# A change to a kernel

A Trainium2 kernel in Tile. Each change is traced through the code before it is run; then its result is given, and at the end why.

## The inputs

From the reference program:

~~~python
D_MODEL = 1024
BATCH = 1
SEQ = 256
DEPTH = 2
DEC_BATCH = 1
DEC_SEQ = 512
PAST_LEN = 128
GRID_W = 64
EPS = 1e-6
SSD_HEADS = 16
SSD_HEAD_DIM = 64
SSD_WIDTH = SSD_HEADS * SSD_HEAD_DIM
SSD_GROUPS = 4
SSD_STATE = 128
SSD_CONV = 5
SSD_CHUNK = 128
SSD_CONV_CH = SSD_WIDTH + 2 * SSD_GROUPS * SSD_STATE
DT_MIN = 0.001
DT_MAX = 0.1
GLA_HEADS = 4
GLA_DK = 64
GLA_DV = 128
GLA_QK_WIDTH = GLA_HEADS * GLA_DK
GLA_WIDTH = GLA_HEADS * GLA_DV
GLA_RANK = 16
GLA_TAU = 16.0
GLA_CHUNK = 64
ATT_HEADS = 8
ATT_KV_HEADS = 2
ATT_HEAD_DIM = 64
ATT_WIDTH = ATT_HEADS * ATT_HEAD_DIM
ATT_KV_WIDTH = ATT_KV_HEADS * ATT_HEAD_DIM
ROPE_THETA = 10000.0
ROPE_N_FREQ = ATT_HEAD_DIM // 4
Q_BLOCK = 128
N_BRANCH = 3
D_FF = -(-8 * D_MODEL // (3 * 256)) * 256
IN_SIZES = (SSD_WIDTH, SSD_CONV_CH, 2 * SSD_HEADS,
            GLA_QK_WIDTH, GLA_QK_WIDTH, GLA_WIDTH, GLA_WIDTH, 2 * GLA_RANK,
            ATT_WIDTH, ATT_KV_WIDTH, ATT_KV_WIDTH,
            N_BRANCH * D_MODEL)
~~~

The reference program's inputs, by name, type and shape:

~~~text
x_prompt: float32 [1, 256, 1024]
x_sample: float32 [1, 512, 1024]
w_in: float32 [2, 1024, 8512]
conv_w: float32 [2, 5, 2048]
conv_b: float32 [2, 2048]
ssd_a_log_f: float32 [2, 16]
ssd_a_log_b: float32 [2, 16]
ssd_dt_bias_f: float32 [2, 16]
ssd_dt_bias_b: float32 [2, 16]
ssd_d: float32 [2, 16]
ssd_norm_w: float32 [2, 1024]
gla_w2_f: float32 [2, 16, 256]
gla_b_f: float32 [2, 256]
gla_w2_b: float32 [2, 16, 256]
gla_b_b: float32 [2, 256]
gla_norm_w: float32 [2, 128]
att_q_norm_w: float32 [2, 64]
att_k_norm_w: float32 [2, 64]
w_br_ssd: float32 [2, 1024, 1024]
w_br_gla: float32 [2, 512, 1024]
w_br_attn: float32 [2, 512, 1024]
w_out: float32 [2, 1024, 1024]
norm1_w: float32 [2, 1024]
norm2_w: float32 [2, 1024]
w_ffn_in: float32 [2, 1024, 5632]
w_ffn_out: float32 [2, 2816, 1024]
final_norm_w: float32 [1024]
~~~

## The kernel

This version passes the check below. Parts that the changes do not touch are left out, as marked.

~~~python
import heapq
from contextlib import contextmanager
import numpy as np
import concourse.bass as bass
import concourse.tile as tile
from concourse import mybir
F32 = mybir.dt.float32
F32R = mybir.dt.float32r
I32 = mybir.dt.int32
AF = mybir.ActivationFunctionType
ALU = mybir.AluOpType
AX = mybir.AxisListType
P = 128
D = 1024
L = 2
TA, TB = 256, 512
T = TA + TB
NT = T // P
HT = T // 2
# ... lines 20 to 26 left out
GRID_W = 64
CW = T + 2
# ... lines 29 to 70 left out
class View:
# ... lines 72 to 79 left out
    def __getitem__(self, idx):
# ... lines 81 to 83 left out
        for i, (n, s) in enumerate(self.dims):
            o = 0 if (i == 0 and self.buf.space in "SP") else 1
            x = idx[i] if i < len(idx) else slice(None)
            if isinstance(x, slice):
                a, b, st = x.indices(n)
# ... lines 89 to 93 left out
    def bitcast(self, dt):
        return self._new(self.dims, self.off, dt, ("bitcast", dt))
    def unsqueeze(self, i):
        d = list(self.dims)
        d.insert(i, (1, 0))
        return self._new(d, self.off, self.dtype, ("unsqueeze", i))
    def to_broadcast(self, shape):
        d = [(n, s if m == n else 0) for n, (m, s) in zip(shape, self.dims)]
        return self._new(d, self.off, self.dtype, ("to_broadcast", list(shape)))
    def rearrange(self, pat, **kw):
        lhs, rhs = (self._parse(x) for x in pat.split("->"))
        size, stride = dict(kw), {}
        for names, (n, s) in zip(lhs, self.dims):
            known = 1
            for x in names:
                known *= size.get(x, 1)
            for x in names:
                size.setdefault(x, n // known)
            for x in reversed(names):
                stride[x] = s
                s *= size[x]
        dims = []
        for names in rhs:
            names = [x for x in names if size[x] != 1] or names[:1]
            n, s = 1, stride[names[-1]]
            for x in reversed(names):
                assert stride[x] == s * n, pat
                n *= size[x]
            dims.append((n, s))
        return self._new(dims, self.off, self.dtype, ("rearrange", pat, kw))
# ... lines 124 to 205 left out
        self.phase, self.name, self.space, self.bufs, self.fifo = phase, name, space, bufs, fifo
# ... lines 207 to 219 left out
class Plan:
# ... lines 221 to 226 left out
    def tile(self, phase, shape, dtype, tag, bufs=1, space="S", fifo=True):
        key = (phase, tag)
        if key not in self.tags:
            self.tags[key] = Tag(phase, tag, space, bufs, fifo)
        t = self.tags[key]
        n = 1
        for x in shape[1:]:
            n *= x
        t.size = max(t.size, n)
        b = Buf(self, space, shape, dtype, t)
        t.queue.append(b)
        return b.view()
# ... lines 239 to 251 left out
        deps, bufs = set(), set()
# ... lines 253 to 279 left out
        op.bufs = [b for b in bufs if b.tag is not None]
# ... lines 281 to 450 left out
    def take(self, op):
        new = [b for b in op.bufs if b.slot is None]
# ... lines 453 to 474 left out
            self.homes[space, kind] = (sbuf if space == "S" else psum).tile([P, n], kind, tag=f"base{kind}",
                                                                            name=f"base_{space}_{len(self.homes)}")
# ... lines 477 to 488 left out
        self.plan, self.phase, self.space, self.bufs, self.fifo = plan, phase, space, bufs, fifo
    def tile(self, shape, dtype, tag, name=None, bufs=None):
        return self.plan.tile(self.phase, shape, dtype, tag, bufs or self.bufs, self.space, self.fifo)
class Builder:
# ... lines 493 to 496 left out
        self.pe, self.act, self.dve, self.pool, self.sp = (
            Proxy(self.plan, e) for e in ("tensor", "scalar", "vector", "gpsimd", "sync"))
    def phase(self):
        self.plan.phases += 1
        self.mp = Pool(self.plan, self.plan.phases)
# ... lines 502 to 518 left out
    def gemm_a(self, units, acts, halves=((0, 1),)):
        ws = [self.early.pop(u) if u in self.early else self.wunit(*u) for u in units]
        ps = self.pg.tile([P, 1024], F32, tag="g")
        kt = len(acts)
        for hs, ks in [(hs, ks) for hs in halves for ks in (range(kt - 1), range(kt - 1, kt))]:
            for wi, ais in ((0, (0, 1)), (1, (0,))):
                for k in ks:
                    w = ws[k // 4][wi][:, (k % 4) * P:(k % 4 + 1) * P]
                    for ai in ais:
                        for h in hs:
# ... lines 529 to 553 left out
    def evac_extra(self, i, t, o):
# ... lines 555 to 558 left out
        else:
            d = self.gin[:, t, 64:128].rearrange("p (x c) -> p x c", x=2)
            self.dve.tensor_scalar(out=d[:, :, 16 * (i - 2):16 * (i - 1)],
                                   in0=o.unsqueeze(1).to_broadcast([P, 2, 16]), scalar1=col, scalar2=None,
                                   op0=ALU.mult)
    def split(self, src, pool, taghi, taglo, wcol=None, lo_engine=None):
        hi = pool[0].tile([P, T], F32R, tag=taghi, name=taghi)
        lo = pool[1].tile([P, T], F32R, tag=taglo, name=taglo)
        if wcol is None:
            self.act.activation(hi, src, AF.Copy)
            (lo_engine or self.lo_eng).tensor_tensor(out=lo, in0=src, in1=hi.bitcast(F32), op=ALU.subtract)
        else:
            self.act.activation(hi, src, AF.Copy, scale=wcol)
            self.dve.scalar_tensor_tensor(out=lo, in0=src, scalar=wcol, in1=hi.bitcast(F32),
                                           op0=ALU.mult, op1=ALU.subtract)
        return hi, lo
    def sumsq(self, src, accs, last, eng=None, which=0):
# ... lines 576 to 579 left out
        elif len(accs) <= which:
            accs.append(self.mp.tile([P, T], F32, tag=f"acc{which}"))
            self.act.activation(accs[which], src, AF.Square)
        else:
            sq = self.ev.tile([P, T], F32, tag="eb")
            self.act.activation(sq, src, AF.Square)
            (eng or self.pool).tensor_tensor(out=accs[which], in0=accs[which], in1=sq, op=ALU.add)
    def rstd(self, accs, nat, pool=None, ts=(0, NT)):
        with self.first():
            a, b = ts
            r = (pool or self.cp).tile([P, (b - a) * P], F32, tag="rstd")
            ps = self.pm.tile([P, 512], F32, tag="ma")
            for t in range(a, b):
                for i, acc in enumerate(accs):
                    self.pe.matmul(ps[:, t:t + 1], lhsT=acc[:, t * P:(t + 1) * P], rhs=self.ones[:, 0:1],
                                   start=(i == 0), stop=(i == len(accs) - 1))
            self.act.activation(nat[:, a:b], ps[:, a:b], AF.Sqrt, scale=1.0 / D, bias=self.eps)
            self.dve.reciprocal(out=nat[:, a:b], in_=nat[:, a:b])
            for c in range(a, b, 4):
                e = min(c + 4, b)
                pb = self.pm.tile([P, 512], F32, tag="mb")
                for t in range(c, e):
                    self.pe.matmul(pb[:, (t - c) * P:(t - c + 1) * P], lhsT=nat[:, t:t + 1].to_broadcast([P, P]),
                                   rhs=self.ident, start=True, stop=True)
                self.dve.tensor_copy(r[:, (c - a) * P:(e - a) * P], pb[:, :(e - c) * P])
        return r
    def new_nat(self):
        return self.cp.tile([P, NT], F32, tag="nat", bufs=2)
    def prm(self, c, n=1):
        return self.prms[self.l][:, c:c + n]
    def run(self):
        tc, nc, plan = self.tc, self.nc, self.plan
        with tc.tile_pool(name="dp", bufs=1, space=bass.MemoryType.DRAM) as dp:
            self.dp = dp
            self.cp = self.wp = self.ev = Pool(plan, 0)
# ... lines 615 to 620 left out
                    tc.tile_pool(name="ps", bufs=1, space=bass.MemoryType.PSUM) as ps:
                plan.emit(tc, sb, ps)
    def record(self):
# ... lines 624 to 626 left out
        acc = []
# ... lines 628 to 630 left out
        for k in range(KD):
            with self.first():
# ... lines 633 to 636 left out
                self.sp.dma_start(x, self.a["xT"][k])
                self.x1.append(self.split(x, (self.op, self.op), "op", "op", wcol=self.prm(C_N1 + k)))
            self.sumsq(x, acc, False, (self.pool, self.dve)[k % 2], k % 2)
        self.xsrc = [self.a["xT"][k] for k in range(KD)]
        self.acc = acc
# ... lines 642 to 644 left out
    def consts(self):
        c = self.cp
        self.ident = c.tile([P, P], F32, tag="ident")
        self.sp.dma_start(self.ident, self.a["ident"])
# ... lines 649 to 653 left out
        self.sp.dma_start(self.gdm, self.a["gdm"])
# ... lines 655 to 658 left out
        gmf = self.ev.tile([P, T], F32, tag="ld")
        self.sp.dma_start(gmf[:, :P], self.a["gmb"])
        self.gmb = c.tile([P, P], I32, tag="gmb")
        self.dve.tensor_copy(self.gmb, gmf[:, :P])
        self.prms = []
        for l in range(L):
            t = c.tile([P, NPRM], F32, tag=f"prm{l}")
            with self.first():
                self.sp.dma_start(t, self.a["prm"][l])
            self.prms.append(t)
    def layer(self, l):
# ... lines 670 to 673 left out
        self.d_gv = dram("d_gv", [2, NT, P, 256])
# ... lines 675 to 678 left out
        self.d_ce = dram("d_ce", [2, 16, NT])
# ... lines 680 to 682 left out
        self.rows = self.cp.tile([P, 144], F32, tag="rows")
        self.sp.dma_start(self.rows, self.a["rows"][l:l + 1, :].to_broadcast([P, 144]))
        rnat = self.new_nat()
        self.rnat = rnat
        self.r1 = self.rstd(self.acc, rnat)
        self.phase()
        self.gla_qk(0)
        self.gin = self.cp.tile([P, NT, P], F32, tag="sn")
        self.pool.memset(self.gin, 0.0)
        self.att_tables()
        kn = self.mp.tile([P, NT, P], F32, tag="kn")
        vn = self.mp.tile([P, NT, P], F32, tag="vn")
        def evac(t, o):
            self.act.activation(kn[:, t, :], o[:, 0:P], AF.Copy, scale=rnat[:, t:t + 1])
            self.act.activation(vn[:, t, :], o[:, P:2 * P], AF.Copy, scale=rnat[:, t:t + 1])
        self.gemm_b(l, "akv", 0, evac)
        kT = self.att_keys(kn)
        self.o_att = []
        for j in range(2):
            q = self.mp.tile([P, NT, 256], F32, tag="q", bufs=2)
            self.gemm_b(l, "aq", j, lambda t, o, q=q: self.act.activation(
                q[:, t, :], o, AF.Copy, scale=rnat[:, t:t + 1]))
            self.att_group(j, q, vn, kT)
        self.gla_v(0)
        self.gate_inputs()
        self.ssd_dt()
        for m in range(1, 4):
            self.gla_qk(m)
        self.gla_v(1)
        for m in range(4):
            ps = self.gemm_in(l, "gog", m)
            with self.first():
                ea = self.ev.tile([P, T], F32, tag="ea", bufs=2)
                self.dve.tensor_tensor(out=ea, in0=ps, in1=self.r1, op=ALU.mult)
                self.act.activation(ea, ea, AF.Silu)
                self.sp.dma_start(self.d_gog[m], ea)
        self.phase()
        self.gla_consts()
        o_gla = []
        for p in range(2):
            o_gla += self.gla_pair(p)
        for m in range(8):
# ... lines 725 to 732 stand in the diff
            for c0 in (0, TA + 2, T + 4):
                self.pool.memset(r[:, c0:c0 + 2], 0.0)
            self.raws.append(r)
        nb = 0
        for g in range(4):
            x = self.ssd_inputs(g)
            self.ssd_group(g, *x)
            for _ in range((1, 3, 2, 2)[g]):
                self.gate_branch("g1", "bg", nb, self.o_gla, self.d_part[nb], self.d_part2[nb])
                nb += 1
        self.phase()
        self.lo_eng = self.dve
        acc = []
        yz = []
        for m in range(8):
            ps = self.gemm_in(l, "z", m)
            ea = self.ev.tile([P, T], F32, tag="ea", bufs=2)
            self.dve.tensor_tensor(out=ea, in0=ps, in1=self.r1, op=ALU.mult)
            self.act.activation(ea, ea, AF.Silu)
            y = self.ev.tile([P, T], F32, tag="ld")
            self.sp.dma_start(y, self.d_y[m])
            self.dve.tensor_tensor(out=ea, in0=ea, in1=y, op=ALU.mult)
            pair = self.mp.tile([P, 2, T], F32R, tag="yz", bufs=8)
            hi, lo = pair[:, 0, :], pair[:, 1, :]
            wc = self.prm(C_SW + m)
            self.act.activation(hi, ea, AF.Copy, scale=wc)
            self.dve.scalar_tensor_tensor(out=lo, in0=ea, scalar=wc, in1=hi.bitcast(F32),
                                           op0=ALU.mult, op1=ALU.subtract)
            yz.append((hi, lo))
            self.sumsq(ea, acc, False)
        rs = self.rstd(acc, self.new_nat(), pool=self.mp)
# ... lines 764 to 766 left out
        acc = []
        x2 = []
        for m in range(8):
            ps = self.gemm_a([(l, "wo", m, 0), (l, "wo", m, 1)], mg)
            x = self.ev.tile([P, T], F32, tag="ld")
            self.sp.dma_start(x, self.xsrc[m])
            self.dve.tensor_tensor(out=x, in0=ps, in1=x, op=ALU.add)
            self.sp.dma_start(self.d_x2[m], x)
            x2.append(self.split(x, (self.op, self.op), "op", "op", wcol=self.prm(C_N2 + m)))
            self.sumsq(x, acc, False)
        r2 = self.rstd(acc, self.new_nat())
# ... lines 778 to 780 left out
        acc = []
        x1 = []
        for ci, (c0, n) in enumerate(FF_CHUNKS):
            hid = []
            for j in range(c0, c0 + n):
                psg = self.gemm_a([(l, "fg", j, 0), (l, "fg", j, 1)], x2)
# ... lines 787 to 789 left out
                psu = self.gemm_a([(l, "fu", j, 0), (l, "fu", j, 1)], x2)
# ... lines 791 to 795 left out
                self.act.activation(hi, ea, AF.Copy)
                self.dve.tensor_tensor(out=lo, in0=ea, in1=hi.bitcast(F32), op=ALU.subtract)
                hid.append((hi, lo))
            for m in range(8):
                us = [(l, "fo", m, c0 // 4 + q) for q in range(-(-n // 4))]
                if last and ci == len(FF_CHUNKS) - 1 and m == 7:
                    self.finish(self.gemm_a(us, hid, ((0,), (1,))), xa, acc)
                    break
                ps = self.gemm_a(us, hid)
                if ci == 0:
                    xa[m] = self.mp.tile([P, T], F32, tag=f"xa{m}")
                    self.sp.dma_start(xa[m], self.d_x2[m])
                self.dve.tensor_tensor(out=xa[m], in0=ps, in1=xa[m], op=ALU.add)
                if ci == len(FF_CHUNKS) - 1:
                    if not last:
                        self.sp.dma_start(self.d_x[m], xa[m])
# ... lines 812 to 814 left out
                        self.sumsq(xa[m], acc, False)
                    else:
                        self.sumsq(xa[m], acc, False)
                        self.act.activation(xa[m], xa[m], AF.Copy, scale=self.prm(C_FN + m))
        self.x1, self.acc = x1, acc
        self.lo_eng = self.pool
        self.xsrc = [self.d_x[m] for m in range(8)]
    def finish(self, ps, xa, acc):
        nat = self.new_nat()
        sq = self.ev.tile([P, T], F32, tag="eb")
        for h in range(2):
            hs = slice(h * HT, (h + 1) * HT)
            self.dve.tensor_tensor(out=xa[7][:, hs], in0=ps[:, hs], in1=xa[7][:, hs], op=ALU.add)
            self.act.activation(sq[:, hs], xa[7][:, hs], AF.Square)
            self.act.activation(xa[7][:, hs], xa[7][:, hs], AF.Copy, scale=self.prm(C_FN + 7))
            rf = self.rstd(acc + [sq], nat, ts=(3 * h, 3 * h + 3))
            for m in range(8):
                eng = self.pool if m in (0, 2, 4) else self.dve
                eng.tensor_tensor(out=xa[m][:, hs], in0=xa[m][:, hs], in1=rf, op=ALU.mult)
                self.sp.dma_start(self.a["yT"][m, :, hs], xa[m][:, hs])
    def gla_qk(self, m):
        ps = self.gemm_in(self.l, "gqk", m)
        with self.first():
# ... lines 838 to 842 left out
            self.sp.dma_start(self.d_gqk[m], ea)
    def gla_v(self, j):
        def evac(t, o):
            ea = self.ev.tile([P, T], F32, tag="ea", bufs=2)
            self.act.activation(ea[:, :256], o, AF.Copy, scale=self.rnat[:, t:t + 1])
            self.sp.dma_start(self.d_gv[j, t], ea[:, :256])
        self.gemm_b(self.l, "gv", j, evac)
    def gate_inputs(self):
        dtg = self.ev.tile([P, T], F32, tag="eb")
        for a, b in ((0, 4), (4, 6)):
            ps = self.pm.tile([P, 512], F32, tag="ma")
            for t in range(a, b):
                self.pe.transpose(ps[:, (t - a) * P:(t - a + 1) * P], self.gin[:, t, :], self.ident)
            self.dve.tensor_copy(dtg[:, a * P:b * P], ps[:, :(b - a) * P])
        self.dtg = dtg
        gh = self.ev.tile([P, T], F32R, tag="ld")
        self.act.activation(gh[64:128], dtg[64:128], AF.Copy)
        self.glr = self.cp.tile([P, T], F32R, tag="glr")
        self.act.activation(self.glr[0:64], dtg[64:128], AF.Copy)
        self.dve.tensor_tensor(out=self.glr[64:128], in0=dtg[64:128], in1=gh[64:128].bitcast(F32), op=ALU.subtract)
    def gate_branch(self, gname, bname, m, acts, part_in, part_out, rs=None):
        l = self.l
        ps = self.gemm_in(l, gname, m)
# ... lines 866 to 872 left out
        with self.first():
            self.dve.tensor_tensor(out=ea, in0=ps2, in1=ea, op=ALU.mult)
            if part_in is not None:
                pi = self.ev.tile([P, T], F32, tag="ld")
                self.sp.dma_start(pi, part_in)
                self.pool.tensor_tensor(out=ea, in0=ea, in1=pi, op=ALU.add)
            if part_out is not None:
                self.sp.dma_start(part_out, ea)
# ... lines 881 to 883 left out
            self.act.activation(hi, ea, AF.Copy)
            self.pool.tensor_tensor(out=lo, in0=ea, in1=hi.bitcast(F32), op=ALU.subtract)
        return hi, lo
    def att_tables(self):
        mp = self.mp
        cs = self.ev.tile([P, 2, 4, 64], F32, tag="ea", bufs=2)
        self.sp.dma_start(cs, self.a["rope"])
        self.rtab = []
        for i in range(2):
            w = self.rows[:, 16 + 64 * i:80 + 64 * i]
            t = mp.tile([P, 2, 4, 64], F32, tag=f"rt{i}")
            self.pool.tensor_tensor(out=t[:, 0], in0=cs[:, 0], in1=w.unsqueeze(1).to_broadcast([P, 4, 64]),
# ... lines 896 to 902 left out
    def qk_rstd(self, src, nh, tag):
        mp = self.mp
        ss = mp.tile([P, NT, nh], F32, tag="ss" + tag, bufs=2)
        for t in range(NT):
            sq = mp.tile([P, 256], F32, tag="qsq", bufs=2)
            self.act.activation(sq[:, :64 * nh], src[:, t, :], AF.Square)
            self.dve.tensor_reduce(out=ss[:, t, :], in_=sq[:, :64 * nh].rearrange("p (h d) -> p h d", d=64),
                                    axis=AX.X, op=ALU.add)
        self.act.activation(ss, ss, AF.Sqrt, scale=1.0 / 64, bias=self.eps)
        self.dve.reciprocal(out=ss, in_=ss)
        return ss
    def rope(self, src, t, nh, r, tab):
        mp = self.mp
# ... lines 916 to 922 left out
        self.dve.tensor_tensor(out=a3, in0=v, in1=r[:, t, :].unsqueeze(2).to_broadcast([P, nh, 64]), op=ALU.mult)
        self.dve.tensor_tensor(out=b3, in0=a3, in1=tab[:, 0, tp].unsqueeze(1).to_broadcast([P, nh, 64]), op=ALU.mult)
# ... lines 925 to 934 left out
        mp = self.mp
# ... lines 936 to 956 left out
        mp = self.mp
# ... lines 958 to 982 left out
    def att_heads(self, t, i, span, nk, j, qT, kT, v2, oh, ol):
        mp = self.mp
# ... lines 985 to 987 left out
        for x in range(2):
# ... lines 989 to 1004 left out
            p3 = pt[:, :nk].rearrange("p (k c) -> p k c", c=P)
# ... lines 1006 to 1023 left out
        mp = self.mp
# ... lines 1025 to 1033 left out
    def log_sig_scan(self, d, p):
        mp = self.mp
        v = mp.tile([P, T], F32, tag="gv")
        for s in range(2):
# ... lines 1038 to 1040 left out
            self.act.activation(v[:, s * HT:(s + 1) * HT], ps[:, :HT], AF.Identity,
                                 bias=self.prm(C_GB + 2 * d + p))
# ... lines 1043 to 1048 left out
        self.act.activation(ln, u, AF.Ln)
        self.dve.scalar_tensor_tensor(out=u, in0=u, scalar=-1.0, in1=e, op0=ALU.add, op1=ALU.subtract)
        self.pool.tensor_tensor(out=ln, in0=ln, in1=u, op=ALU.subtract)
        self.dve.scalar_tensor_tensor(out=v, in0=v, scalar=0.0, in1=ln, op0=ALU.min, op1=ALU.subtract)
        c = mp.tile([P, T], F32, tag="gc")
        for n in range(0, T, 64):
# ... lines 1055 to 1057 left out
            self.dve.tensor_tensor_scan(out=ci, data0=self.ones[:, 0:64], data1=vi, initial=0.0,
                                         op0=ALU.mult, op1=ALU.add)
        return c
    def gla_pair(self, p):
        mp = self.mp
        q = mp.tile([P, T], F32, tag="q")
        self.sp.dma_start(q, self.d_gqk[p])
        k = mp.tile([P, T], F32, tag="k")
        self.sp.dma_start(k, self.d_gqk[2 + p])
        v = mp.tile([P, NT, 256], F32, tag="v")
        self.sp.dma_start(v, self.d_gv[p].rearrange("t p c -> p t c"))
        A = mp.tile([P, NT, 2, P], F32, tag="A")
        o = mp.tile([P, NT, 256], F32, tag="o")
        ss = self.cp.tile([P, NT, 2], F32, tag="oss", bufs=2)
        for d in range(2):
# ... lines 1073 to 1076 left out
            dec = self.cp.tile([P, 30], F32, tag="gdec", bufs=2)
            d12 = dec[:, 0:12]
            self.act.activation(d12, c12[:, :, end], AF.Exp, scale=1.0 / 16)
            d62 = d12.rearrange("p (t x) -> p t x", x=2)
            l62 = c12[:, :, end].rearrange("p (t x) -> p t x", x=2)
            self.dve.tensor_tensor(out=dec[:, 12:18], in0=l62[:, :, 0], in1=l62[:, :, 1], op=ALU.add)
            d128 = dec[:, 18:24]
            self.act.activation(d128, dec[:, 12:18], AF.Exp, scale=1.0 / 16)
            dd = mp.tile([P, T], F32, tag="ge")
            self.pool.tensor_tensor(out=dd.rearrange("p (n c) -> p n c", c=64), in0=c12,
                                    in1=c12[:, :, ref:ref + 1].to_broadcast([P, 12, 64]), op=ALU.subtract)
            eq = mp.tile([P, T], F32, tag="gu")
            self.act.activation(eq, dd, AF.Exp, scale=1.0 / 16)
# ... lines 1090 to 1095 left out
            self.act.activation(ke, dd, AF.Exp, scale=-1.0 / 16)
            self.dve.tensor_tensor(out=ke, in0=ke, in1=k, op=ALU.mult)
            qc = mp.tile([P, T], F32, tag="qc")
            self.act.activation(qc, c, AF.Exp, scale=1.0 / 16)
            self.dve.tensor_tensor(out=qc, in0=qc, in1=q, op=ALU.mult)
            qc4 = qc.rearrange("p (t x c) -> p t x c", x=2, c=64)
            qy = mp.tile([P, NT, 2, 64], F32, tag="qy")
# ... lines 1103 to 1106 left out
            self.pool.tensor_tensor(out=qc4[:, :, snd, :], in0=qc4[:, :, snd, :],
                                    in1=d62[:, :, fst:fst + 1].to_broadcast([P, NT, 64]), op=ALU.mult)
            ku = mp.tile([P, T], F32, tag="ku")
            self.pool.tensor_tensor(out=ku.rearrange("p (n c) -> p n c", c=64), in0=c12,
                                    in1=c12[:, :, end:end + 1].to_broadcast([P, 12, 64]), op=ALU.subtract)
            self.act.activation(ku, ku, AF.Exp, scale=-1.0 / 16)
# ... lines 1113 to 1116 left out
            self.pool.tensor_tensor(out=kz4[:, :, fst, :], in0=ku4[:, :, fst, :],
                                    in1=d62[:, :, snd:snd + 1].to_broadcast([P, NT, 64]), op=ALU.mult)
            self.pool.tensor_copy(kz4[:, :, snd, :], ku4[:, :, snd, :])
            for t0, t1 in SEQS:
                prev = None
                order = range(t0, t1) if d == 0 else range(t1 - 1, t0 - 1, -1)
                for t in order:
# ... lines 1124 to 1130 left out
                    if d == 0:
                        self.dve.tensor_tensor(out=A[:, t], in0=dg,
                                                in1=self.gdm.unsqueeze(1).to_broadcast([P, 2, P]), op=ALU.mult)
                        self.dve.tensor_copy(A[0:64, t, :, 64:128], of[0:64])
                    else:
                        self.dve.copy_predicated(out=A[:, t], mask=self.gmb.unsqueeze(1).to_broadcast([P, 2, P]),
                                                  data=dg)
                        self.dve.tensor_copy(A[64:128, t, :, 0:64], of[64:128])
                    if d == 1 or prev is not None:
                        po = self.pm.tile([P, 512], F32, tag="mb")
                        if prev is not None:
                            self.pe.matmul(po[:, 0:256], lhsT=qc[:, sl], rhs=prev, start=True, stop=(d == 0))
                        if d == 1:
                            for h in range(2):
                                self.pe.matmul(po[:, h * P:(h + 1) * P], lhsT=A[:, t, h, :],
                                                 rhs=v[:, t, h * P:(h + 1) * P], start=(prev is None),
                                                 stop=(prev is None or h == 1))
                        if d == 0:
                            self.act.activation(o[:, t, :], po[:, 0:256], AF.Copy)
                        elif t == t0:
                            self.dve.tensor_copy(o[:, t, :], po[:, 0:256])
                        else:
                            self.dve.tensor_tensor(out=o[:, t, :], in0=po[:, 0:256], in1=o[:, t, :], op=ALU.add)
                    if d == 1:
                        for h in range(2):
                            jk = self.cp.tile([P, P], F32, tag="jk")
                            self.act.activation(jk, o[:, t, h * P:(h + 1) * P], AF.Square,
                                                 accum_out=ss[:, t, h:h + 1])
                    if t != order[-1]:
                        kp = self.pm.tile([P, 512], F32, tag="ma")
                        self.pe.transpose(kp[:, :P], kz[:, sl], self.ident)
                        kn = mp.tile([P, P], F32, tag="kn", bufs=2)
                        self.act.activation(kn, kp[:, :P], AF.Copy)
                        sp = self.pm.tile([P, 512], F32, tag="mb")
                        self.pe.matmul(sp[:, 0:256], lhsT=kn, rhs=v[:, t, :], start=True, stop=True)
                        new = mp.tile([P, 256], F32, tag="st", bufs=2)
                        self.pool.memset(new[0:64, 128:256], 0.0)
                        self.pool.memset(new[64:128, 0:128], 0.0)
                        for h in range(2):
                            r, cc = slice(64 * h, 64 * h + 64), slice(P * h, P * h + P)
                            if prev is None:
                                self.dve.tensor_copy(new[r, cc], sp[r, cc])
                            else:
                                self.dve.scalar_tensor_tensor(out=new[r, cc], in0=prev[r, cc],
                                                               scalar=d128[r, t:t + 1], in1=sp[r, cc],
                                                               op0=ALU.mult, op1=ALU.add)
                        prev = new
        self.act.activation(ss, ss, AF.Sqrt, scale=1.0 / 128, bias=self.eps)
        self.dve.reciprocal(out=ss, in_=ss)
        res = []
        gog = []
        for h in range(2):
            g = mp.tile([P, T], F32, tag=f"og{h}", bufs=2)
            self.sp.dma_start(g, self.d_gog[2 * p + h])
            gog.append(g)
        for t in range(NT):
            o3 = o[:, t, :].rearrange("p (h c) -> p h c", h=2)
            self.dve.tensor_tensor(out=o3, in0=o3, in1=ss[:, t, :].unsqueeze(2).to_broadcast([P, 2, P]), op=ALU.mult)
            ps = self.pm.tile([P, 512], F32, tag="ma")
            for h in range(2):
                self.pe.transpose(ps[:, h * P:(h + 1) * P], o[:, t, h * P:(h + 1) * P], self.ident)
# ... lines 1192 to 1196 left out
    def ssd_dt(self):
        mp = self.mp
# ... lines 1199 to 1203 left out
        u = self.ev.tile([P, T], F32, tag="ld")
        self.pool.memset(s4, 0.0)
        self.dve.tensor_scalar(out=v[r], in0=dtg[r], scalar1=self.prm(C_DTB)[r], scalar2=None, op0=ALU.add)
        self.dve.scalar_tensor_tensor(out=e[r], in0=v[r], scalar=-1.0, in1=v[r], op0=ALU.mult, op1=ALU.min)
        self.act.activation(e[r], e[r], AF.Exp)
        self.pool.tensor_scalar(out=u[r], in0=e[r], scalar1=1.0, scalar2=None, op0=ALU.add)
        self.act.activation(s4[r], u[r], AF.Ln)
        self.dve.scalar_tensor_tensor(out=u[r], in0=u[r], scalar=-1.0, in1=e[r], op0=ALU.add, op1=ALU.subtract)
        self.pool.tensor_tensor(out=s4[r], in0=s4[r], in1=u[r], op=ALU.subtract)
        self.dve.scalar_tensor_tensor(out=s4[r], in0=v[r], scalar=0.0, in1=s4[r], op0=ALU.max, op1=ALU.add)
        na = mp.tile([P, 1], F32, tag="na")
        self.act.activation(na[r], self.prm(C_AL)[r], AF.Exp)
        self.dve.tensor_scalar(out=v[r], in0=s4[r], scalar1=na[r], scalar2=-1.0, op0=ALU.mult, op1=ALU.mult)
        for t in range(NT):
            z = slice(t * P, (t + 1) * P)
            self.dve.tensor_tensor_scan(out=s4[64:80, z], data0=self.ones[0:16, :], data1=v[0:16, z], initial=0.0,
                                         op0=ALU.mult, op1=ALU.add)
            self.dve.tensor_tensor_scan(out=s4[96:112, z][:, ::-1], data0=self.ones[32:48, :],
                                         data1=v[32:48, z][:, ::-1], initial=0.0, op0=ALU.mult, op1=ALU.add)
        s43 = s4.rearrange("p (t c) -> p t c", c=P)
        self.sp.dma_start(self.d_cs[0], s4[64:80])
        self.sp.dma_start(self.d_cs[1], s4[96:112])
        self.sp.dma_start(self.d_ce[0], s43[64:80, :, 127])
        self.sp.dma_start(self.d_ce[1], s43[96:112, :, 0])
        ce = mp.tile([P, 2, 16, NT], F32, tag="ce")
        self.sp.dma_start(ce.rearrange("p d h t -> p (d h t)"),
                          self.d_ce.rearrange("d h t -> (d h t)").unsqueeze(0).to_broadcast([P, 192]))
        sn = self.cp.tile([P, NT, P], F32, tag="sn")
        for a, b in ((0, 4), (4, 6)):
            ps = self.pm.tile([P, 512], F32, tag="ma")
            for t in range(a, b):
                self.pe.transpose(ps[:, (t - a) * P:(t - a + 1) * P], s4[:, t * P:(t + 1) * P], self.ident)
            self.dve.tensor_copy(sn[:, a:b, :].rearrange("p t c -> p (t c)"), ps[:, :(b - a) * P])
        self.dtn = sn[:, :, 0:64].rearrange("p t (d x) -> p t d x", d=2)[:, :, :, 0:16]
        self.csn = sn[:, :, 64:128].rearrange("p t (d x) -> p t d x", d=2)[:, :, :, 0:16]
        self.ecs = self.cp.tile([P, NT, 2, 16], F32, tag="ecs")
        self.fac = self.cp.tile([P, NT, 2, 16], F32, tag="fac")
        self.dec = self.cp.tile([P, NT, 2, 16], F32, tag="dec")
        cev = ce.rearrange("p d h t -> p t d h")
        self.act.activation(self.ecs, self.csn, AF.Exp)
        self.act.activation(self.dec, cev, AF.Exp)
# ... lines 1245 to 1250 stand in the diff
        return slice(o, o + P)
# ... lines 1252 to 1258 stand in the diff
            ps = self.gemm_in(self.l, "xbc", m)
            raw = self.raws[m % 2]
            self.dve.tensor_tensor(out=raw[:, 2:2 + TA], in0=ps[:, 0:TA], in1=self.r1[:, 0:TA], op=ALU.mult)
            self.dve.tensor_tensor(out=raw[:, TA + 4:T + 4], in0=ps[:, TA:T], in1=self.r1[:, TA:T], op=ALU.mult)
            acc = mp.tile([P, CW], F32, tag=("cx", "cx", "cB", "cC")[i], bufs=(1, 1, 1, 2)[i])
            self.act.activation(acc, raw[:, 0:CW], AF.Identity, scale=self.prm(C_CW + 5 * m),
                                 bias=self.prm(C_CB + m))
            for k in range(1, 5):
                self.dve.scalar_tensor_tensor(out=acc, in0=raw[:, k:k + CW], scalar=self.prm(C_CW + 5 * m + k),
                                               in1=acc, op0=ALU.mult, op1=ALU.add)
            self.act.activation(acc, acc, AF.Silu)
            if i < 3:
                for a, b in ((0, 3), (3, 6)):
                    pt = self.pm.tile([P, 512], F32, tag="ma")
                    for t in range(a, b):
# ... lines 1274 to 1320 stand in the diff
            pb = {t1 - 1: None}
            for t in range(t1 - 1, t0, -1):
# ... lines 1323 to 1366 stand in the diff
                        out=yt[:, ds_], in0=p4[:, ds_],
                        in1=self.ecs[:, t, ds_, hs].unsqueeze(3).to_broadcast([P, len(here), 4, 64]), op=ALU.mult)
                    for d in here:
                        self.pool.tensor_tensor(out=y0, in0=y0, in1=yt[:, d], op=ALU.add)
                py = self.pm.tile([P, 512], F32, tag="mb")
                for h in range(4):
                    self.pe.matmul(py[:, 64 * h:64 * h + 64], lhsT=W[:, h], rhs=xn[:, t, 64 * h:64 * h + 64],
                                     start=True, stop=True)
                self.dve.tensor_tensor(out=y0, in0=py[:, 0:256].rearrange("p (h c) -> p h c", h=4), in1=y0,
                                        op=ALU.add)
                yp = self.pm.tile([P, 512], F32, tag="mb")
                y2 = y0.rearrange("p h c -> p (h c)")
                for i in range(2):
                    self.pe.transpose(yp[:, i * P:(i + 1) * P], y2[:, i * P:(i + 1) * P], self.ident)
                yT = mp.tile([P, 2, P], F32, tag="yT", bufs=2)
                self.act.activation(yT.rearrange("p i c -> p (i c)"), yp[:, 0:256], AF.Copy)
                self.sp.dma_start(self.d_y[2 * g:2 * g + 2, :, t * P:(t + 1) * P].rearrange("i p c -> p i c"), yT)
                if t < t1 - 1:
                    pf = self.ssd_state(g, 0, t, xn, bn, pf)
def _rope_tables():
    rows = TB // GRID_W
    f = np.float32
    row = np.repeat(np.arange(rows, dtype=f), GRID_W)
    col = np.tile(np.arange(GRID_W, dtype=f), rows)
    inv = (f(10000.0) ** (-np.arange(16, dtype=f) / f(16))).astype(f)
    ang = np.stack([row[:, None] * inv, col[:, None] * inv], axis=1)
    cos, sin = np.cos(ang).astype(f), np.sin(ang).astype(f)
    c = np.stack([cos, cos], axis=2).reshape(4, P, 64)
    s = np.stack([-sin, sin], axis=2).reshape(4, P, 64)
    return np.ascontiguousarray(np.stack([c, s], 0).transpose(2, 0, 1, 3))
def _shape_consts():
    f = np.float32
    s, c = np.arange(P)[:, None], np.arange(P)[None, :]
    mul = np.stack([(c >= s), (c <= s)], 1).astype(f)
# ... lines 1401 to 1403 left out
    return dict(ident=np.eye(P, dtype=f), mUL=mul, gdm=gdm.astype(f), gmb=gmb, rope=_rope_tables())
def _layout(inp):
# ... lines 1406 to 1412 left out
    rows = np.zeros((L, 144), f)
# ... lines 1414 to 1419 left out
    for l in range(L):
        z, xbc, dt, gq, gk, gv, gog, glr, aq, ak, av, gates = np.split(i["w_in"][l], cuts, axis=1)
        extra = np.split(np.concatenate([dt, glr], 1), 4, axis=1)
# ... lines 1423 to 1453 left out
        rows[l, 0:16] = i["ssd_d"][l]
        rows[l, 16:80] = i["att_q_norm_w"][l]
        rows[l, 80:144] = i["att_k_norm_w"][l]
# ... lines 1457 to 1459 left out
    out.update(wts=wts, prm=prm, rows=rows, w2=w2, **_shape_consts())
# ... lines 1461 to 1476 left out
~~~

## The check

Each version is built for the chip and then run in the instruction-level simulator with its race detector on. The run must end, and the outputs must be finite and agree with the reference within bounds. A version can fail by a data race, a semaphore race, a deadlock, NaN or inf, wrong values, a read of memory that it has not written, or a refusal by the build. The simulator fills memory that was never written with NaN and refuses most reads of bytes that still belong to an earlier tile. Tile gives a tile its slot at its first write; tiles of one tag take their slots in the order in which the code first writes them, while other ready work may be reordered; a deadlock over slots is found when the kernel is built. The race detector takes semaphore waits and drains, with what follows from them, as order. Queue order serves between TensorE's matmuls and transposes, except in the row-tile case below; on another engine it does not order a compute instruction's write after an earlier compute instruction's read, whatever the distance. It also counts as data races, when nothing orders them, two engines on one PSUM bank and 32-partition quadrant, reads included; two matmuls from different row tiles of one tiling mode into one bank and quadrant; and two Pool instructions in which different Q7 cores both read or both write the same 16 partitions, the cores being counted from each operand's start partition. A wait on an engine's compute instruction covers its earlier compute instructions. Most reads of SBUF or PSUM bytes last written under another tensor's name are refused, padding included.

## Change 1, to the kernel above

~~~diff
--- before.py
+++ after.py
@@ -725,8 +725,10 @@
             self.gate_branch("g2", "ba", m, self.o_att, None, self.d_part[m])
         self.o_gla = [self.split(o, (self.op, self.op), "op", "op") for o in o_gla]
         self.phase()
-        self.mul_ = self.mp.tile([P, 2, P], F32, tag="mul")
-        self.sp.dma_start(self.mul_, self.a["mUL"])
+        upper = self.mp.tile([P, P], F32, tag="mul")
+        self.sp.dma_start(upper, self.a["mUL"][:, 0, :])
+        self.below = self.mp.tile([P, P], I32, tag="below")
+        self.dve.tensor_scalar(out=self.below, in0=upper, scalar1=-1.0, scalar2=1.0, op0=ALU.mult, op1=ALU.add)
         self.raws = []
         for i in range(2):
             r = self.mp.tile([P, T + 6], F32, tag=f"raw{i}")
@@ -1245,6 +1247,11 @@
         self.dve.tensor_tensor(out=self.fac, in0=cev, in1=self.csn, op=ALU.subtract)
         self.act.activation(self.fac, self.fac, AF.Exp)
         self.dve.tensor_tensor(out=self.fac, in0=self.fac, in1=self.dtn, op=ALU.mult)
+        ld = mp.tile([P, NT, 2, 16], F32, tag="lnd")
+        self.dve.tensor_scalar(out=ld, in0=self.dtn, scalar1=2.0 ** -60, scalar2=None, op0=ALU.max)
+        self.act.activation(ld, ld, AF.Ln)
+        self.lds = self.csn
+        self.dve.tensor_tensor(out=self.lds, in0=ld, in1=self.csn, op=ALU.subtract)
     @staticmethod
     def toff(t):
         o = t * P + (2 if t >= 2 else 0)
@@ -1252,7 +1259,7 @@
     def ssd_inputs(self, g):
         mp = self.mp
         xn = mp.tile([P, NT, 256], F32, tag="xn")
-        bn = mp.tile([P, 2, NT, P], F32R, tag="bn")
+        bn = mp.tile([P, NT, P], F32, tag="bn")
         res = []
         for i in range(4):
             m = 4 * g + i
@@ -1274,47 +1281,31 @@
                         tr = self.pe.transpose(pt[:, (t - a) * P:(t - a + 1) * P], acc[:, self.toff(t)], self.ident)
                         if t == a:
                             self.plan.reserve(tr, xn if i < 2 else bn)
-                    dst = xn[:, a:b, i * P:(i + 1) * P] if i < 2 else bn[:, 0, a:b, :]
+                    dst = xn[:, a:b, i * P:(i + 1) * P] if i < 2 else bn[:, a:b, :]
                     p3 = pt[:, :(b - a) * P].rearrange("p (t c) -> p t c", c=P)
                     self.act.activation(dst, p3, AF.Copy)
-                    if i == 2:
-                        self.dve.tensor_tensor(out=bn[:, 1, a:b, :], in0=p3, in1=dst.bitcast(F32), op=ALU.subtract)
             if i >= 2:
                 res.append(acc)
-        c2 = mp.tile([P, 2, CW], F32R, tag="c2")
-        self.act.activation(c2[:, 0, :], acc, AF.Copy)
-        self.dve.tensor_tensor(out=c2[:, 1, :], in0=acc, in1=c2[:, 0, :].bitcast(F32), op=ALU.subtract)
-        return xn, bn, res[0], res[1], c2
-    def three(self, o, lhs, rhs):
-        for n, (a, b) in enumerate(((0, 0), (0, 1), (1, 0))):
-            self.pe.matmul(o, lhsT=lhs(a), rhs=rhs(b), start=(n == 0), stop=(n == 2))
+        return xn, bn, res[0], res[1]
     def ssd_state(self, g, d, t, xn, bn, prev):
         mp = self.mp
         hs = slice(4 * g, 4 * g + 4)
-        xs = mp.tile([P, 4, 64], F32, tag="xs", bufs=2)
+        xs = mp.tile([P, 4, 64], F32, tag="xs", bufs=3)
         x3 = xn[:, t, :].rearrange("p (h c) -> p h c", h=4)
         self.pool.tensor_tensor(out=xs, in0=x3, in1=self.fac[:, t, d, hs].unsqueeze(2).to_broadcast([P, 4, 64]),
                                 op=ALU.mult)
-        x2 = [mp.tile([P, 256], F32R, tag="x2" + "hl"[i], bufs=2 - i) for i in range(2)]
-        xf = xs.rearrange("p h c -> p (h c)")
-        self.act.activation(x2[0], xf, AF.Copy)
-        self.dve.tensor_tensor(out=x2[1], in0=xf, in1=x2[0].bitcast(F32), op=ALU.subtract)
         ps = self.pm.tile([P, 512], F32, tag="mb")
-        self.three(ps[:, 0:256], lambda a: bn[:, a, t, :], lambda b: x2[b])
-        new = mp.tile([P, 4, 64], F32, tag=f"sst{d}", bufs=2)
+        self.pe.matmul(ps[:, 0:256], lhsT=bn[:, t, :], rhs=xs.rearrange("p h c -> p (h c)"), start=True, stop=True)
+        new = mp.tile([P, 4, 64], F32, tag=f"sst{d}", bufs=(2, 4)[d])
         p3 = ps[:, 0:256].rearrange("p (h c) -> p h c", h=4)
         if prev is None:
             self.act.activation(new, p3, AF.Copy)
         else:
-            self.pool.tensor_tensor(out=new, in0=prev[0], in1=self.dec[:, t, d, hs].unsqueeze(2).to_broadcast([P, 4, 64]),
+            self.pool.tensor_tensor(out=new, in0=prev, in1=self.dec[:, t, d, hs].unsqueeze(2).to_broadcast([P, 4, 64]),
                                     op=ALU.mult)
             self.dve.tensor_tensor(out=new, in0=p3, in1=new, op=ALU.add)
-        n2 = [mp.tile([P, 256], F32R, tag=f"sn{d}" + "hl"[i], bufs=(2, 3)[d]) for i in range(2)]
-        nf = new.rearrange("p h c -> p (h c)")
-        self.act.activation(n2[0], nf, AF.Copy)
-        self.dve.tensor_tensor(out=n2[1], in0=nf, in1=n2[0].bitcast(F32), op=ALU.subtract)
-        return new, n2
-    def ssd_group(self, g, xn, bn, bT, cT, c2):
+        return new
+    def ssd_group(self, g, xn, bn, bT, cT):
         mp = self.mp
         hs = slice(4 * g, 4 * g + 4)
         for t0, t1 in SEQS:
@@ -1323,44 +1314,37 @@
                 pb[t - 1] = self.ssd_state(g, 1, t, xn, bn, pb[t])
             pf = None
             for t in range(t0, t1):
-                R = mp.tile([P, 2, 4, P], F32, tag="R", bufs=2)
+                R = mp.tile([P, 2, 4, P], F32, tag="R", bufs=3)
                 for d in range(2):
                     self.sp.dma_start(R[:, d], self.d_cs[d, hs, t * P:(t + 1) * P].unsqueeze(0)
                                       .to_broadcast([P, 4, P]))
+                for d in range(2):
+                    for h in range(4):
+                        self.act.activation(R[:, d, h], R[:, d, h], AF.Exp,
+                                            bias=self.lds[:, t, d, 4 * g + h:4 * g + h + 1])
+                self.dve.copy_predicated(out=R[:, 0], mask=self.below.unsqueeze(1).to_broadcast([P, 4, P]),
+                                         data=R[:, 1])
                 ps = self.pm.tile([P, 512], F32, tag="ma")
                 self.pe.matmul(ps[:, :P], lhsT=bT[:, self.toff(t)], rhs=cT[:, self.toff(t)], start=True, stop=True)
-                S = mp.tile([P, 2, P], F32, tag="S", bufs=2)
-                self.dve.tensor_tensor(out=S, in0=ps[:, :P].unsqueeze(1).to_broadcast([P, 2, P]), in1=self.mul_,
-                                        op=ALU.mult)
-                self.pool.tensor_tensor(out=R[:, 0], in0=R[:, 0],
-                                        in1=self.csn[:, t, 0, hs].unsqueeze(2).to_broadcast([P, 4, P]),
-                                        op=ALU.subtract)
-                for h in range(4):
-                    self.dve.scalar_tensor_tensor(out=R[:, 0, h], in0=R[:, 1, h],
-                                                   scalar=self.csn[:, t, 1, 4 * g + h:4 * g + h + 1],
-                                                   in1=R[:, 0, h], op0=ALU.subtract, op1=ALU.min)
-                self.act.activation(R[:, 0], R[:, 0], AF.Exp)
+                jk = self.cp.tile([P, P], F32, tag="jk")
+                sd = mp.tile([P, 5], F32, tag="sd", bufs=2)
+                self.dve.tensor_tensor(out=jk, in0=ps[:, :P], in1=self.ident, op=ALU.mult)
+                self.dve.tensor_reduce(out=sd[:, 4:5], in_=jk, axis=AX.X, op=ALU.add)
+                self.dve.scalar_tensor_tensor(out=sd[:, 0:4], in0=self.dtn[:, t, 1, hs], scalar=sd[:, 4:5],
+                                              in1=self.rows[:, hs], op0=ALU.mult, op1=ALU.add)
                 W = mp.tile([P, 4, P], F32, tag="W", bufs=2)
-                self.pool.tensor_tensor(out=W, in0=S[:, 1].unsqueeze(1).to_broadcast([P, 4, P]),
-                                        in1=self.dtn[:, t, 1, hs].unsqueeze(2).to_broadcast([P, 4, P]), op=ALU.mult)
-                for h in range(4):
-                    self.dve.scalar_tensor_tensor(out=W[:, h], in0=S[:, 0],
-                                                   scalar=self.dtn[:, t, 0, 4 * g + h:4 * g + h + 1],
-                                                   in1=W[:, h], op0=ALU.mult, op1=ALU.add)
-                self.dve.tensor_tensor(out=W, in0=W, in1=R[:, 0], op=ALU.mult)
-                yt = mp.tile([P, 2, 4, 64], F32, tag="yt", bufs=2)
+                self.dve.tensor_tensor(out=W, in0=ps[:, :P].unsqueeze(1).to_broadcast([P, 4, P]), in1=R[:, 0],
+                                       op=ALU.mult)
                 x3 = xn[:, t, :].rearrange("p (h c) -> p h c", h=4)
                 y0 = mp.tile([P, 4, 64], F32, tag="y0", bufs=2)
-                self.pool.tensor_tensor(out=y0, in0=x3,
-                                        in1=self.rows[:, hs].unsqueeze(2).to_broadcast([P, 4, 64]),
-                                        op=ALU.mult)
+                self.pool.tensor_tensor(out=y0, in0=x3, in1=sd[:, 0:4].unsqueeze(2).to_broadcast([P, 4, 64]), op=ALU.mult)
                 here = [d for d, pv in enumerate((pf, pb[t])) if pv is not None]
                 if here:
+                    yt = mp.tile([P, 2, 4, 64], F32, tag="yt", bufs=2)
                     pa = self.pm.tile([P, 512], F32, tag="ma")
                     for d in here:
-                        st = (pf, pb[t])[d][1]
-                        self.three(pa[:, 256 * d:256 * d + 256], lambda a: c2[:, a, self.toff(t)],
-                                   lambda b, st=st: st[b])
+                        self.pe.matmul(pa[:, 256 * d:256 * d + 256], lhsT=cT[:, self.toff(t)],
+                                       rhs=(pf, pb[t])[d].rearrange("p h c -> p (h c)"), start=True, stop=True)
                     ds_ = slice(here[0], here[-1] + 1)
                     p4 = pa.rearrange("p (d h c) -> p d h c", d=2, h=4)
                     self.dve.tensor_tensor(
~~~

### Trace

1. The diff, hunk by hunk.
 - Phase setup: `mul_` [P,2,P] becomes `upper` [P,P] (tag "mul") plus `self.below`, I32 [P,P].
 - `ssd_dt`: adds `ld` (tag "lnd", 6·2·16 fp32 = 768 B) and writes `self.lds` over the `self.csn` view.
 - `ssd_inputs`: `bn` becomes F32 [P,NT,P]; `c2` and `three` go.
 - `ssd_state`: one fp32 matmul, xs bufs 3, sst1 bufs 4; the F32R splits go and the return is a single tile.
 - `ssd_group`: R bufs 3, eight ACT Exps with bias, `copy_predicated`, `jk`, `sd`, W from PSUM times R, `yt` moved under `if here`, `pa` from one matmul per direction.

2. Mask. `mul = np.stack([(c >= s), (c <= s)], 1)` has s on partitions, so `a["mUL"][:, 0, :]` is [128,128] with 1 where c>=s. `scalar1=-1.0, scalar2=1.0` gives 1-upper: s=5, c=3 gives 1; s=5, c=5 gives 0; s=5, c=9 gives 0. These are exact in int32. The DVE op reads the whole of `upper`, which the DMA wrote under the same tile. `below` is written in full before its first read.

3. In-place `lds`. Is `csn` overwritten before its readers are done? `self.ecs` (ACT) and `self.fac` (DVE) read it in earlier lines, so Tile tracks a write after read on the same tile and orders the subtract behind them. `out` and `in1` are the same elements, which is an exact overlap; as a two-source op it has no 2-port mode according to the Trainium skill page on VectorE, so no half runs ahead. `fac` was computed from true csn. In the printed lines every later read of csn in `ssd_group` is removed. The three columns of hunk 2 (`dtn`, `csn`, `ld`) are all [P,6,2,16].

4. Ln input. `op0=ALU.max` with 2^-60 keeps the input positive, so ln is at least -41.6. The elements of dtn come from s4 rows 0:16 and 32:48, transposed into sn columns 0:16 and 32:48, all written. The result is finite.

5. Algebra off the diagonal. R[:,d,h] holds cs_d[c] and the bias is ln dt_d[s] - cs_d[s], so Exp gives dt_d[s]·exp(cs_d[c]-cs_d[s]). For c>s the old min chose d=0, because the forward scan is decreasing, and S[:,0] supplied dt0. The new R[:,0] is kept there. For c<s `below`=1 and R[:,1] is copied, which is dt1 with the backward decay. These match the old W.

6. Diagonal. The old W held ps·(dt0+dt1); the new W holds ps·dt0 only. Is dt1 lost? `jk` = ps·ident, the row reduce puts ps[s,s] in sd[:,4], and `sd[:,0:4] = dtn[:,t,1,hs]*sd[:,4:5] + rows[:,hs]`. y0 = x·sd adds ps[s,s]·dt1·x at its own position, plus the skip weight rows 0:16. The sum is complete. Columns 0:4 and 4 of `sd` are disjoint and both are written before y0 reads 0:4.

7. Wrong triangle. At c=0, s=127, d=0 the exponent is cs0[0]-cs0[127]+ln dt, a positive number. The removed `min` kept it out of Exp. If the total decay over 128 positions passes about 88, Exp yields inf in R[:,0] there, and likewise in R[:,1] at c>s. Does it reach W? `copy_predicated` replaces R[:,0] for every c<s by R[:,1]'s valid side, and does not take R[:,1] for c>=s. It selects rather than multiplies, so no inf·0 arises. W multiplies only selected values, at most dt. An inf could therefore exist only in R between two instructions. Whether the decay gets that large depends on `C_AL` and on the dt bias data, whose lines are left out. This stays an open risk, not a finding.

8. Precision. bn, xs, states, cT are plain fp32 where three F32R products stood; fp32 matmuls already serve py, so accuracy does not drop. cs + lds rounds as the old difference did, apart from adding ln dt first. The rounding error stays near one part in 2^24 of the magnitude, small for sums of a few hundred.

9. Slots of sst1. The second sequence runs t=5,4,3, producing pb[4], pb[3], pb[2]; all three live until the forward loop reaches them, at t=2, 3 and 4. With 4 slots this fits: slot 0 holds pb[0] of the first sequence and slots 1 to 3 hold these. sst0 holds prev and new, two of 2. xs is released after its matmul. R lives for one t, with 3 slots. In the order of the code no tile needs more slots than its tag has.

10. `jk` is in `cp`, shared with the accumulate scratch of `gla_pair`, same [P,P] shape. Each new jk is written fully by the multiply, read once by the reduce and then released, so a single slot serialises trips but closes no circle.

11. PSUM. ps "ma" is written by PE and read only by DVE, in the ident product and in W; its last read precedes pa in code order. pa for d=0 uses columns 0:256 and d=1 columns 256:512, each a single start-and-stop matmul; clearing bits at the second start leaves the finished data alone. When only d=1 is present, ds_=slice(1,2) reads only the written half. At t=5 `here` is [0], and at t=2 it is [1]. No Pool instruction touches PSUM.

12. Operands. Pool reads xn, fac, prev, dec, sd: all SBUF. The bias of Exp is a [P,1] fp32 slice. Mask broadcast [P,4,P] and data R[:,1] have the same form as the gmb call. `yt` is read only under `if here`. bn is written for t 0..5 through (0,3) and (3,6), and `reserve` still names bn.

13. Removed blocks. The waits carried by the splits are gone with them. The new PE reads of xs, new, cT and bn are tracked per tile. R is rewritten by DMA into a reused slot after W's read is released.

14. Space in this phase, per partition. Added: bn F32 3072, xs 1024, sst1 2048, R 4096, sd 40. Removed: bn F32R 6144, c2 6160, x2 3072, sn0/sn1 10240, S 2048. The net falls. If each dtype has its own home, F32 grows by about 7.5 KiB; the total cannot be formed from the printed lines.

15. Weighing. The algebra, diagonal, slots and banks close. The riskiest access is Exp on the wrong triangle of R, closed for the output by the `copy_predicated` line. What remains is an inf noticed on the way, and less so a space limit. A pass is the forecast.

Verdict before the run: it passes the check (chance of passing: 70 in 100).

### Result

The version produced NaN or inf.

~~~text
NonfiniteError: dt.float32@cell3_5_4142_set+768:[[1552, 128], [1, 128]]_acted has 492 nonfinite elements, 3.0029296875%
~~~

## Trying a fix

Step 7 names it, as an open risk: `Exp` on the unselected triangle. 492 of 128 × 128 is the reported 3.0029296875%, the size of one `R[:, d, h]`; offset 768 and row 1552 likely belong to its storage. The check refuses it before `copy_predicated`. Each exponent needs a cap.

~~~diff
--- before.py
+++ after.py
@@ -1321,6 +1321,8 @@
                 for d in range(2):
                     for h in range(4):
-                        self.act.activation(R[:, d, h], R[:, d, h], AF.Exp,
-                                            bias=self.lds[:, t, d, 4 * g + h:4 * g + h + 1])
+                        self.dve.tensor_scalar(out=R[:, d, h], in0=R[:, d, h],
+                                               scalar1=self.lds[:, t, d, 4 * g + h:4 * g + h + 1], scalar2=80.0,
+                                               op0=ALU.add, op1=ALU.min)
+                        self.act.activation(R[:, d, h], R[:, d, h], AF.Exp)
                 self.dve.copy_predicated(out=R[:, 0], mask=self.below.unsqueeze(1).to_broadcast([P, 4, P]),
                                          data=R[:, 1])
~~~

The capped exponent gives at most about 5.5e34, which is finite. Selected entries are at most ln dt, far below 80, so W keeps its values. The add runs in fp32 on identical elements in place, with no new tile or byte of space. Eight more Vector instructions per trip may shift the schedule, a small risk; wrong values or a race hidden behind the first message weigh more. Chance of passing: 86 in 100.

The patched version passed the check.

The run confirms that capping the argument at 80.0 removes the refusal and leaves the outputs within bounds; the patched version was not run on a chip. It does not show in which group, trip, head or direction `R` overflowed. The patch cures the fault, since no `Exp` is given an argument that overflows. It gives up the bias fused into the `Exp` and adds eight Vector instructions on `R` per trip, each ahead of its activation.

## Why change 1 failed

An intermediate result must be finite as well: the message refuses an activation's output, while the check's text speaks of finite outputs. Before the change, `op1=ALU.min` took the lower of the two directions' differences ahead of `Exp`, so its argument was nonpositive up to rounding. By the code, W reads only the selected side, so a chip would likely discard the infinities; this was not run.

The trace in hindsight. Step 7 reached the place. It wrote that the exponent is "a positive number", that `min` had kept it out of Exp, and that an inf could exist "only in R between two instructions". The exponent is positive only where the total decay outweighs ln dt, which is negative for a dt below 1. It then left the matter as an open risk, and step 15 counted it "closed for the output by the `copy_predicated` line". That weighed the wrong thing: the check refuses a nonfinite value on the way too, so later selection closes nothing.

The size was left entirely to `C_AL` and the bias. The printed lines allowed a rough estimate: the difference spans up to 127 positions, so 88 needs an average decay of about 0.7 per position, which at a dt of `DT_MAX = 0.1` is a decay rate of about 7; adding ln dt raises that slightly. This does not prove overflow without the decay rates, but it makes it a leading risk instead of a remainder.

Steps 5 and 6 hold as algebra for the selected values, and the patched version keeps them, since its cap lies far above ln dt. The run showed no second fault.

To carry over. When a change moves a min or mask from before an Exp to after it, bound the exponent on the discarded side as well, because a check that inspects an activation's result fails on an inf that later code would drop.
